# A change to a kernel

A Trainium2 kernel in Tile for eight cores. Each change is traced through the code before it is run; then its result is given, and at the end why.

## The inputs

From the reference program:

~~~python
D_MODEL = 1024
BATCH = 1
SEQ = 256
DEPTH = 2
HEAD_DIM = 64
H_A = 4
H_B = 4
H_C = 8
D_MIX = (H_A + H_B + H_C) * HEAD_DIM
IDX_HEADS = 8
IDX_DIM = 64
TOPK_MAX = 256
DILATIONS = ((128, 1), (512, 4), (2048, 16))
Q_BLOCK = 128
D_FF = 2816
N_MOD = 9
IN_COLS = 3 * D_MIX + IDX_HEADS * IDX_DIM + IDX_DIM + IDX_HEADS
EPS = 1e-6
kernel_name = 'hybrid_dsa_stickbreak_dilated_macaron_adaln'
_drawn_inputs = setup_float32
def setup_float32(seed: int = 0) -> dict:
    key = jax.random.key(0)
    ks = jax.random.split(key, 24)
    f32 = jnp.float32
    L, D = DEPTH, D_MODEL
    def nrm(k, shape, scale):
        return jax.random.normal(k, shape, f32) * scale
    def gain(k, shape):
        return 1.0 + 0.05 * jax.random.normal(k, shape, f32)
    return {
        'x': nrm(ks[0], (BATCH, SEQ, D), 1.0),
        'c': nrm(ks[1], (BATCH, D), 1.0),
        'w_ada': nrm(ks[2], (L, D, N_MOD * D), 0.5 * D ** -0.5),
        'b_ada': nrm(ks[3], (L, N_MOD * D), 0.02),
        'norm_ffn1': gain(ks[4], (L, D)),
        'w_gate1': nrm(ks[5], (L, D, D_FF), D ** -0.5),
        'w_up1': nrm(ks[6], (L, D, D_FF), D ** -0.5),
        'w_down1': nrm(ks[7], (L, D_FF, D), D_FF ** -0.5),
        'norm_mix': gain(ks[8], (L, D)),
        'w_in': nrm(ks[9], (L, D, IN_COLS), D ** -0.5),
        'qn_a': gain(ks[10], (L, HEAD_DIM)),
        'kn_a': gain(ks[11], (L, HEAD_DIM)),
        'qn_c': gain(ks[12], (L, HEAD_DIM)),
        'kn_c': gain(ks[13], (L, HEAD_DIM)),
        'g_out': gain(ks[14], (L, D_MIX)),
        'w_out': nrm(ks[15], (L, D_MIX, D), D_MIX ** -0.5),
        'norm_ffn2': gain(ks[16], (L, D)),
        'w_gate2': nrm(ks[17], (L, D, D_FF), D ** -0.5),
        'w_up2': nrm(ks[18], (L, D, D_FF), D ** -0.5),
        'w_down2': nrm(ks[19], (L, D_FF, D), D_FF ** -0.5),
    }
def setup_float32(seed=0):
    import zlib
    import numpy as np
    out = dict(_drawn_inputs(seed))
    spreads = {}
    factors = {'norm_ffn1': 3.479,
     'qn_a': 6.543,
     'kn_a': 7.548,
     'qn_c': 5.5,
     'kn_c': 6.939,
     'norm_ffn2': 4.286}
    for name, (base, spread) in spreads.items():
        noise = np.random.default_rng([zlib.crc32(name.encode()), seed]).standard_normal(out[name].shape)
        drawn = base * np.exp(spread * noise) if base else spread * noise
        out[name] = jnp.asarray(drawn.astype(out[name].dtype))
    for name, factor in factors.items():
        out[name] = (out[name] * factor).astype(out[name].dtype)
    return out
def setup_inputs():
    return {k: jnp.asarray(v).astype(jnp.bfloat16) for k, v in setup_float32(0).items()}
~~~

## The kernel

This version passes the check below. Parts that the changes do not touch are left out, as marked.

~~~python
import contextlib
import numpy as np
import concourse.bass as bass
from concourse import mybir
BF = mybir.dt.bfloat16
H16 = mybir.dt.float16
F32 = mybir.dt.float32
I32 = mybir.dt.int32
ALU = mybir.AluOpType
ACT = mybir.ActivationFunctionType
AX = mybir.AxisListType
GROUPS = [list(range(8))]
# ... lines 13 to 78 left out
def _body(tc, ins, out):
    nc = tc.nc
    cn = {k: nc.inline_tensor(v, name="c_" + k) for k, v in _consts().items()}
    with contextlib.ExitStack() as es:
# ... lines 83 to 85 left out
        def mm_tile(shape, dt=F32, name="mm"):
            return ps.tile(shape, dt, name=name, tag="mm", bufs=6)
        def sm_tile(shape, dt=F32, name="sm"):
            return ps.tile(shape, dt, name=name, tag="sm", bufs=2)
        def tmp(shape, dt, name, bufs=1):
            return rot.tile(shape, dt, name=name, tag=name, bufs=bufs)
        def mm(*a, **k):
            return nc.tensor.matmul(*a, **k)
# ... lines 94 to 96 left out
        def start(dst, src, after=None):
            i = nc.sync.dma_start(out=dst, in_=src)
            if after is not None:
                tc.add_manual_dep(i.ins, after.ins.name, SYNC, reason="gate")
            if len(chain) >= DEPTH:
                tc.add_manual_dep(i.ins, chain[-DEPTH].ins.name, SYNC, reason="pace")
# ... lines 103 to 105 left out
        def issue(n=None, after=None):
            n = len(todo) if n is None else n
            for dst, src in todo[:n]:
                start(dst, src, after)
            del todo[:n]
        rows = pool.tile([64, 128], BF, name="rows")
        nc.vector.memset(rows[:], 0.0)
        ada = {0: pool.tile([128, 9216], BF, name="ada0"), 1: None}
        def load_ada(l, m0, m1):
            dma(ada[l][:, m0 * 1024:m1 * 1024], ins["w_ada"][l][:, m0 * 1024:m1 * 1024])
# ... lines 116 to 119 left out
        crow = pool.tile([1, 128], BF, name="crow")
        nc.sync.dma_start(out=crow[:], in_=ins["c"][:, :])
        scr = pool.tile([128, 1], F32, name="scr")
        scr2 = pool.tile([128, 1], F32, name="scr2")
        nc.vector.memset(scr[:], 0.0)
        one = pool.tile([1, 1], BF, name="one")
        nc.vector.memset(one[:], 1.0)
# ... lines 127 to 154 stand in the diff
                t = pool.tile([128, 8, 352], BF, name=f"{n}{l}{i}", tag=n, bufs=2)
                s = ins[f"{nm}{i}"][l].rearrange("(j p) f -> p j f", p=128)
                for a in range(2):
                    dma(t[:, 4 * a:4 * a + 4], s[:, 4 * a:4 * a + 4])
                r.append(t)
            return r
        def load_down(l, i):
            d = pool.tile([128, 3, 1024], BF, name=f"wd{l}{i}", tag="wd", bufs=2)
            for b in range(2):
                dma(d[:, b, :], ins[f"w_down{i}"][l][b * 128:b * 128 + 128, :])
            dma(d[0:96, 2, :], ins[f"w_down{i}"][l][256:352, :])
            return d
        def alloc_in(l):
            return (pool.tile([128, 8, 648], BF, name=f"wi{l}"), pool.tile([128, 8, 512], BF, name=f"wh{l}"))
        def load_in(l, part):
            w = ins["w_in"][l]
            ti, th = win[l]
            if part == 0:
                s = w[:, 768:1352].rearrange("(j p) f -> p j f", p=128)
                for a in range(4):
                    dma(ti[:, 2 * a:2 * a + 2, 0:512], s[:, 2 * a:2 * a + 2, 0:512])
            else:
                dma(ti[:, :, 576:648], w[:, 1280:1352].rearrange("(j p) f -> p j f", p=128))
                dma(ti[:, :, 512:576], w[:, bass.ds(hd * 64 + 1608, 64)].rearrange("(j p) f -> p j f", p=128))
                for dst, off, idx in ((0, 0, hd), (64, 2120, pid), (128, 256, hd), (192, 2632, pid),
                                      (256, 512, hd), (320, 1864, hd), (384, 3144, pid), (448, 1352, hd)):
                    dma(th[:, :, dst:dst + 64], w[:, bass.ds(idx * 64 + off, 64)].rearrange("(j p) f -> p j f", p=128))
        def load_out(l):
            t = pool.tile([128, 12, 128], BF, name=f"wo{l}")
            dma(t[0:64, 0:8], ins["w_out"][l][512:1024, :].rearrange("(k p) f -> p k f", p=64))
            dma(t[64:128, 0:8], ins["w_out"][l][0:512, :].rearrange("(k p) f -> p k f", p=64))
            dma(t[0:64, 8:12], ins["w_out"][l][0:256, :].rearrange("(k p) f -> p k f", p=64))
# ... lines 187 to 201 stand in the diff
        gsc = pool.tile([128, 3], F32, name="gsc")
        nc.vector.memset(gsc[:], 0.5)
        nc.vector.memset(gsc[:, 1:2], 1.0)
        wz = pool.tile([128, 512], H16, name="wz")
        nc.vector.memset(wz[:], 0.0)
        def warm(n):
            t = mm_tile([128, 512], name="warm")
            for i in range(n):
                mm(t[:], lhsT=ident16[:], rhs=wz[:], start=True, stop=True)
# ... lines 211 to 215 left out
        def gather(dst, src, stream):
            exchange(dst, src, stream, repeat="R p f -> S p R f")
        def a2a(dst, src, stream):
            exchange(dst, src, stream, rearrange="R p S f -> S p R f")
        md = {l: pool.tile([128, 9], F32, name=f"md{l}") for l in range(2)}
        gain = {l: pool.tile([128, 3], F32, name=f"gain{l}") for l in range(2)}
        gates = {l: pool.tile([128, 3], F32, name=f"gate{l}") for l in range(2)}
        def mods_send(l, ms, name):
            nm = len(ms)
            p = sm_tile([128, nm, 8], name="pm" + name)
            for i, m in enumerate(ms):
                for b in range(8):
                    mm(p[:, i, b:b + 1], lhsT=ada[l][:, m * 1024 + b * 128:m * 1024 + b * 128 + 128], rhs=cond[:], start=True, stop=True)
            ms_ = pool.tile([128, 8, nm], F32, name="ms" + name)
            nc.scalar.copy(ms_[:], p[:].rearrange("p m b -> p b m"))
            mr = pool.tile([128, 8, nm], F32, name="mr" + name)
            a2a(mr[:], ms_[:], "M")
            return mr
        def mods_recv(l, mr, nm, name, spans):
            red = pool.tile([128, nm], F32, name="red" + name)
            first = nc.vector.tensor_reduce(out=red[:], in_=mr[:].rearrange("p r m -> p m r"), axis=AX.X, op=ALU.add)
            o = 0
            for a, b in spans:
                nc.vector.tensor_add(md[l][:, a:b], red[:, o:o + b - a], colt[:, l * 9 + a:l * 9 + b])
                o += b - a
            return first
        def gain_cols(l, s0, s1):
            nc.vector.scalar_tensor_tensor(out=gain[l][:, s0:s1], in0=md[l][:, 3 * s0 + 1:3 * s1 - 1:3], scalar=1.0,
# ... lines 244 to 250 stand in the diff
        xT = [pool.tile([128, 128], F32, name=f"xT{h}") for h in range(2)]
        xp = sm_tile([128, 256], BF, name="xp")
        for h in range(2):
            nc.tensor.transpose(xp[:, h * 128:(h + 1) * 128], x0[:, h, :], identb[:])
# ... lines 255 to 273 stand in the diff
            st = sm_tile([128, 1], name="st")
# ... lines 275 to 285 stand in the diff
            rb = [None, None]
            def r_first(h):
                ms = tmp([128, 1], F32, "msf", 2)
                nc.vector.tensor_reduce(out=ms[:], in_=rcv[:, h, :, 130:132].bitcast(F32).rearrange("p k c -> p c k"), axis=AX.X, op=ALU.add)
                rc = tmp([128, 1], F32, "rcf", 2)
# ... lines 291 to 301 stand in the diff
                if rc is not None:
                    rp = sm_tile([128, 128], name="rp")
                    mm(rp[:], lhsT=rc[:].to_broadcast([128, 128]), rhs=identf[:], start=True, stop=True)
                    rb[h] = tmp([128, 128], F32, "rbf", 2)
                    nc.scalar.copy(rb[h][:], rp[:])
                bc = tmp([128, 2], F32, "bcol", 3)
                nc.vector.tensor_copy(bc[0:n, :], p[0:n, :, 128])
                t1 = tmp([128, 2, 128], F32, "t1", 3)
                nc.vector.tensor_mul(t1[0:n, 0, :], p[0:n, 0, 0:128], rb[h][0:n, :])
                sg = tmp([128, 128], F32, "sg", 3)
                nc.scalar.activation(sg[0:n, :], t1[0:n, 0, :], ACT.Silu, bias=bc[0:n, 0:1])
                nc.vector.tensor_mul(t1[0:n, 1, :], p[0:n, 1, 0:128], rb[h][0:n, :])
                flush()
                def fin_():
                    nc.vector.scalar_tensor_tensor(out=hid[h][0:n, b, :], in0=t1[0:n, 1, :], scalar=bc[0:n, 1:2],
                                                   in1=sg[0:n, :], op0=ALU.add, op1=ALU.mult)
                pend.append(fin_)
                return first
# ... lines 320 to 335 left out
            def finish(h, rs):
                if nxt is None:
                    def last():
                        po = mm_tile([128, 128], name="po")
                        mm(po[:], lhsT=xT[h][:], rhs=identf[:], start=True, stop=False)
                        for k in range(8):
                            mm(po[:], lhsT=rs[:, k, :], rhs=dgate[:], start=False, stop=(k == 7))
                        xo = tmp([128, 128], BF, "xo", 2)
                        nc.vector.tensor_copy(xo[:], po[:])
                        gather(fin[:, h], xo[:], "AB"[h])
                        nc.sync.dma_start(out=out[0, h * 128:(h + 1) * 128, :], in_=fin[:, h].rearrange("p r f -> p (r f)"))
                    return last, lambda: None
                nl, ns, nr = nxt
                box = []
                def a():
                    acc = mm_tile([128, 128], name="acc")
                    for k in range(8):
                        mm(acc[:], lhsT=ident16[:], rhs=rs[:, k, :], start=(k == 0), stop=(k == 7))
                    residual(acc[:], l, s, h)
                    box.append(x_first(nl, ns, h))
                def b():
                    x_send(box[0], h, nr)
                return a, b
# ... lines 359 to 370 stand in the diff
            post = hook() if hook else None
            block(1, 1)
# ... lines 373 to 387 stand in the diff
                if i == 0 or n < 128:
                    k = sum(x[2] == n for x in blocks)
                    nc.scalar.copy(bc[0:n, i:i + k], pb[0:n, i:i + k])
            bd = tmp([128, nb, 128], H16, "bd" + name)
# ... lines 392 to 411 stand in the diff
            hs = (slice(0, 128), slice(128, 256))
            def own(j):
                return rm[:, bass.ds(hf, 1), j, 0:128].rearrange("p o t -> p (o t)")
            def stats(h):
                ms[h] = tmp([128, 1], F32, "ms", 2)
                nc.vector.tensor_reduce(out=ms[h][:], in_=rm[:, h, :, 130:132].bitcast(F32).rearrange("p k c -> p c k"), axis=AX.X, op=ALU.add)
                rc[h] = tmp([128, 1], F32, "rc", 2)
                nc.gpsimd.tensor_tensor(out=rc[h][:], in0=ms[h][:], in1=phalf[:, 0:1], op=ALU.pow)
                e2[h] = tmp([128, 1], F32, "e2", 2)
                nc.vector.tensor_scalar(out=e2[h][:], in0=ms[h][:], scalar1=EPS, scalar2=None, op0=ALU.mult)
                rinv[h] = tmp([128, 1], F32, "rinv", 2)
                nc.vector.tensor_mul(rinv[h][:], ms[h][:], rc[h][:])
            def spread(h):
                rp = sm_tile([128, 256], name="rp2")
                mm(rp[:, 128:256], lhsT=rinv[h][:].to_broadcast([128, 128]), rhs=identf[:], start=True, stop=False, skip_group_check=True)
                mm(rp[:, 0:128], lhsT=rc[h][:].to_broadcast([128, 128]), rhs=identf[:], start=False, stop=True, skip_group_check=True)
                nc.scalar.copy(rib[:, hs[h]], rp[:, 128:256])
# ... lines 429 to 435 stand in the diff
                        mm(pqk[:, q, hs[h]], lhsT=th[:, j, q * 128:q * 128 + 128], rhs=rm[:, h, j, 0:128],
                           start=(h == 0 and q == 0 and j == 0), stop=False, skip_group_check=True)
            def proj_v(h):
                for j in range(8):
                    mm(pv[:, h, :], lhsT=rm[:, h, j, 0:128], rhs=th[:, j, 256:448], start=(h == 0 and j == 0), stop=False, skip_group_check=True)
            def rank1(dst, lhsT, rhs):
                mm(dst, lhsT=lhsT, rhs=rhs, start=False, stop=True, skip_group_check=True)
            KK = tmp([128, 256], H16, "KK")
            ki2 = tmp([128, 256], H16, "ki2")
            QK = tmp([128, 2, 256], H16, "QK")
# ... lines 446 to 453 stand in the diff
                sqk = tmp([128, 2, 128], F32, "sqk", 2)
                nc.scalar.activation(sqk[:], pqk[:, :, hs[h]], ACT.Square)
                return sqk
            def norm1(h, sqk):
                pn = sm_tile([128, 4], name="pn")
                for q in range(2):
                    mm(pn[:, 2 * q:2 * q + 2], lhsT=sqk[:, q, :], rhs=blk[:], start=True, stop=True)
                nv = tmp([128, 4], F32, "nv", 2)
                nc.vector.tensor_scalar(out=nv[:], in0=pn[:], scalar1=1.0 / 64, scalar2=e2[h][:], op0=ALU.mult, op1=ALU.add)
                nr = tmp([128, 4], F32, "nr", 2)
                nc.gpsimd.tensor_tensor(out=nr[:], in0=nv[:], in1=phalf[:, 0:4], op=ALU.pow)
                return nr
            def norm2(h, nr):
                nk2 = tmp([128, 4, 64], F32, "nk2", 2)
                nc.scalar.copy(nk2[:], nr[:].unsqueeze(2).to_broadcast([128, 4, 64]))
                pnb = sm_tile([128, 2, 128], name="pnb")
                for q in range(2):
                    mm(pnb[:, q, :], lhsT=nk2[:, 2 * q:2 * q + 2, :].rearrange("p a b -> p (a b)"), rhs=identf[:], start=True, stop=True)
                nb = tmp([128, 2, 128], F32, "nb", 2)
                if h == 0:
                    nc.scalar.mul(nb[:, 0, :], pnb[:, 0, :], gam[:, l:l + 1])
                    nc.scalar.copy(nb[:, 1, :], pnb[:, 1, :])
                else:
# ... lines 477 to 507 stand in the diff
                for j in range(8):
                    mm(pqi[b // 2][:, b % 2, :], lhsT=ti[:, j, b * 128:b * 128 + 128], rhs=own(j), start=(b % 2 == 0 and j == 0), stop=False, skip_group_check=True)
            def bias_qi(b):
# ... lines 511 to 545 stand in the diff
                for g in range(2):
                    for q in range(2):
                        ksrc = (ki2 if q == 0 else KK)[64 * q:64 * q + 64, :]
# ... lines 549 to 556 stand in the diff
            nc.vector.tensor_add(S[:], psc[:], idxmask[:])
            qbr = tmp([128, 128], F32, "qbr")
            nc.scalar.copy(qbr[0:64, :], pqb[0:64, :])
            qb = tmp([128, 128], H16, "qb")
            nc.gpsimd.tensor_tensor(out=qb[0:64, :], in0=qbr[0:64, :], in1=rbq[0:64, bass.ds(hf * 128, 128)], op=ALU.mult)
            def topk():
# ... lines 563 to 569 left out
                        nc.vector.match_replace(out=nwk[:], in_to_replace=m8[:], in_values=wk[:], imm_value=-3.0e38)
                        wk = nwk
                        yield None
            tk = topk()
            def step(n):
                r = None
# ... lines 576 to 582 stand in the diff
            pz = mm_tile([128, 256], name="pz")
            mm(pz[:], lhsT=ident16[:], rhs=maskb[:], start=True, stop=False)
            mm(pz[:], lhsT=qb[0:64, :], rhs=KK[0:64, ::-1], start=False, stop=True)
            tz = tmp([128, 256], F32, "tz")
            nc.scalar.activation(tz[:], pz[:], ACT.Tanh, scale=1.0 / 16)
            uu = tmp([128, 256], F32, "uu")
            nc.gpsimd.tensor_scalar(out=uu[:], in0=tz[:], scalar1=-0.5, scalar2=0.5, op0=ALU.mult, op1=ALU.add)
# ... lines 590 to 592 left out
            rank1(pv[:, 1, :], rib[0:1, hs[1]], br[:, 0:192])
            raw = tmp([128, 2, 128], F32, "raw")
            nc.scalar.mul(raw[:, 0, :], pqk[:, 0, hs[1]], gam[:, l:l + 1])
            nc.scalar.copy(raw[:, 1, :], pqk[:, 1, hs[1]])
# ... lines 597 to 599 left out
            nc.vector.tensor_tensor_scan(out=pp[:, 1:257], data0=uu[:], data1=uu[:], initial=1.0, op0=ALU.mult, op1=ALU.bypass)
            ab = tmp([128, 256], H16, "ab")
# ... lines 602 to 612 left out
            pay = tmp([128, 264], H16, "payo")
# ... lines 614 to 691 left out
            poaq = sm_tile([128, 64], name="poaq")
            for b in range(2):
                mm(poaq[:], lhsT=pta[b][:], rhs=V[:, b, 0:64], start=(b == 0), stop=(b == 1))
            poa = mm_tile([128, 64], name="poa")
# ... lines 696 to 698 left out
            pay2 = tmp([128, 68], H16, "pay2")
            nc.scalar.activation(sqo[:], poaq[:], ACT.Square, scale=rls[:, 3:4], accum_out=sto[:, 3:4])
            nc.vector.scalar_tensor_tensor(out=pay2[:, 0:64], in0=poa[:], scalar=gcol[:, 2 + l:3 + l], in1=rlbs[:], op0=ALU.mult, op1=ALU.mult)
            nc.vector.scalar_tensor_tensor(out=pay2[:, 64:68].bitcast(F32), in0=sto[:, 3:4].to_broadcast([128, 2]), scalar=EPS / 4,
                                           in1=hmask[:], op0=ALU.add, op1=ALU.mult)
            od = pool.tile([128, 8, 68], H16, name=f"od{l}", tag="od")
            gather(od[:].bitcast(I32), pay2[:].bitcast(I32), "B")
            table(ACT.Silu)
            if post:
                post()
            warm(4)
            so = tmp([128, 6], F32, "so")
            ro = tmp([128, 6], F32, "ro")
# ... lines 712 to 766 stand in the diff
        fin = pool.tile([128, 2, 8, 128], BF, name="fin")
        nop = (lambda: None, lambda: None)
        gcol = pool.tile([128, 4], F32, name="gcol")
        gam = pool.tile([128, 2], F32, name="gam")
        for dst, off, idx in ((0, 512, pid), (64, 256, hd)):
            nc.scalar.dma_start(out=rows[32:34, dst:dst + 64], in_=ins["g_out"][:, bass.ds(idx * 64 + off, 64)])
        for dst in (0, 64):
            nc.scalar.dma_start(out=rows[34:36, dst:dst + 64], in_=ins["g_out"][:, bass.ds(hd * 64, 64)])
        for i, n in enumerate(("qn_a", "qn_c", "kn_a", "kn_c")):
# ... lines 776 to 782 stand in the diff
                nc.vector.tensor_copy(gcol[:], rt2[:, 0:4])
# ... lines 784 to 790 stand in the diff
        def hook0b():
            mrd = mods_send(0, [5, 6, 7, 8], "d")
            def post():
                mods_recv(0, mrd, 4, "d", ((5, 9),))
                gain_cols(0, 2, 3)
                gate_cols(0, 1, 3)
            return post
        mrc = []
        def hook1a():
# ... lines 800 to 811 stand in the diff
                maskb = load_const("maskb", [128, 256], cn["maskb"][bass.ds(hf, 1)].rearrange("o p f -> (o p) f"), H16)
                biasc = load_const("biasc", [128, 2, 384], cn["biasc"][bass.ds(pid, 1)].rearrange("o p s f -> (o p) s f"), H16)
                biasa = load_const("biasa", [128, 2, 256], cn["biasa"][bass.ds(pid, 1)].rearrange("o p s f -> (o p) s f"), H16)
                load_ada(0, 5, 7)
                load_ada(0, 7, 9)
                wo[0] = load_out(0)
                gu[0, 2] = load_gu(0, 2)
                wd[0, 2] = load_down(0, 2)
                ada[1] = pool.tile([128, 9216], BF, name="ada1")
                for m in range(0, 9, 2):
                    load_ada(1, m, min(m + 2, 9))
                n1 = len(todo)
                gu[1, 1] = load_gu(1, 1)
                wd[1, 1] = load_down(1, 1)
                win[1] = alloc_in(1)
                load_in(1, 1)
                load_in(1, 0)
                wo[1] = load_out(1)
            else:
                gu[1, 2] = load_gu(1, 2)
# ... lines 832 to 841 stand in the diff
~~~

## The check

Each version is built for the chip and then run in the instruction-level simulator with its race detector on. The run must end, and the outputs must be finite and agree with the reference within bounds. A version can fail by a data race, a semaphore race, a deadlock, NaN or inf, wrong values, a read of memory that it has not written, or a refusal by the build. The simulator fills memory that was never written with NaN and refuses most reads of bytes that still belong to an earlier tile. Tile gives a tile its slot at its first write; tiles of one tag take their slots in the order in which the code first writes them, while other ready work may be reordered; a deadlock over slots is found when the kernel is built.

## Change 1, to the kernel above

~~~diff
--- before.py
+++ after.py
@@ -127,28 +127,25 @@
         def table(fn):
             nc.scalar.activation(scr2[:], scr[:], fn)
         table(ACT.Silu)
-        for m in (0, 1, 3):
+        for m in (0, 1):
             load_ada(0, m, m + 1)
         issue()
-        pid = nc.partition_id()
-        hf = pid % 2
-        hd = pid // 2
+        for i, n in enumerate(("norm_ffn1", "norm_mix", "norm_ffn2")):
+            nc.scalar.dma_start(out=rows[18 + 2 * i:20 + 2 * i, :], in_=ins[n][:, :])
+        ident16 = pool.tile([128, 128], H16, name="ident16")
+        identb = pool.tile([128, 128], BF, name="identb")
         identf = pool.tile([128, 128], F32, name="identf")
-        nc.scalar.dma_start(out=identf[:], in_=cn["identf"][:, :])
+        nc.sync.dma_start(out=ident16[:], in_=cn["ident16"][:, :])
         x0 = pool.tile([128, 2, 128], BF, name="x0")
         dma(x0[:], ins["x"][0].rearrange("(h p) f -> p h f", p=128))
         bada = ins["b_ada"].rearrange("l (m c) -> (l m) c", c=1024)
-        nc.scalar.dma_start(out=rows[0:18, :], in_=bada[:, bass.ds(pid * 128, 128)])
+        pidp = nc.gpsimd.partition_id()
+        nc.gpsimd.dma_start(out=rows[0:18, :], in_=bada[:, bass.ds(pidp * 128, 128)])
         pc_ = sm_tile([128, 1], name="pcond")
         mm(pc_[:], lhsT=crow[:], rhs=one[:], start=True, stop=True)
         cond = pool.tile([128, 1], H16, name="cond")
         nc.scalar.activation(cond[:], pc_[:], ACT.Silu)
-        for i, n in enumerate(("norm_ffn1", "norm_mix", "norm_ffn2")):
-            nc.scalar.dma_start(out=rows[18 + 2 * i:20 + 2 * i, :], in_=ins[n][:, :])
-        ident16 = pool.tile([128, 128], H16, name="ident16")
-        identb = pool.tile([128, 128], BF, name="identb")
-        nc.vector.tensor_copy(identb[:], identf[:])
-        nc.vector.tensor_copy(ident16[:], identf[:])
+        nc.vector.tensor_copy(identb[:], ident16[:])
         def load_gu(l, i):
             r = []
             for n, nm in (("wg", "w_gate"), ("wu", "w_up")):
@@ -187,15 +184,17 @@
             return t
         gu, wd, win, wo = {}, {}, {}, {}
         gu[0, 1] = load_gu(0, 1)
-        issue()
+        issue(3)
+        pid = nc.partition_id()
+        hf = pid % 2
+        hd = pid // 2
         wd[0, 1] = load_down(0, 1)
-        load_ada(0, 2, 3)
-        load_ada(0, 4, 5)
+        load_ada(0, 2, 5)
         win[0] = alloc_in(0)
         load_in(0, 1)
         load_in(0, 0)
         blk = load_const("blk", [128, 2], cn["blk"][:, :], F32)
-        cst = pool.tile([128, 1], F32, name="cst")
+        cst = pool.tile([128, 1], BF, name="cst")
         nc.vector.memset(cst[:], 1.0 / 1024)
         phalf = pool.tile([128, 8], F32, name="phalf")
         nc.vector.memset(phalf[:], -0.5)
@@ -244,7 +243,7 @@
                                            in1=colt[:, 18 + 2 * s0 + l:17 + 2 * s1 + l:2], op0=ALU.add, op1=ALU.mult)
         def gate_cols(l, s0, s1):
             nc.vector.tensor_mul(gates[l][:, s0:s1], md[l][:, 3 * s0 + 2:3 * s1:3], gsc[:, s0:s1])
-        mra = mods_send(0, [0, 1, 3], "a")
+        mra = mods_send(0, [0, 1], "a")
         PW = 132
         def col_pay():
             return tmp([128, PW], H16, "pay", 4)
@@ -255,19 +254,20 @@
         rt = sm_tile([128, 32], BF, name="rt")
         nc.tensor.transpose(rt[:], rows[0:32, :], identb[0:32, 0:32])
         colt = pool.tile([128, 32], F32, name="colt")
+        sq0 = []
         for h in range(2):
             nc.vector.tensor_copy(xT[h][:], xp[:, h * 128:(h + 1) * 128])
+            sq0.append(tmp([128, 128], BF, "sq", 2))
+            nc.scalar.activation(sq0[h][:], xT[h][:], ACT.Square)
         nc.vector.tensor_copy(colt[:], rt[:])
+        nc.vector.tensor_copy(identf[:], ident16[:])
         pay0 = [col_pay() for _ in range(2)]
         def x_first(l, s, h):
             pay = col_pay()
-            sq = tmp([128, 128], F32, "sq", 2)
+            sq = tmp([128, 128], BF, "sq", 2)
             nc.scalar.activation(sq[:], xT[h][:], ACT.Square)
             nc.vector.tensor_scalar(out=pay[:, 0:128], in0=xT[h][:], scalar1=gain[l][:, s:s + 1], scalar2=None, op0=ALU.mult)
-            if s == 0:
-                nc.vector.tensor_copy(pay[:, 128:130], md[l][:, 0:4:3])
-            else:
-                nc.vector.tensor_copy(pay[:, 128:130], md[l][:, 3 * s:3 * s + 1].to_broadcast([128, 2]))
+            nc.vector.tensor_copy(pay[:, 128:130], md[l][:, 3 * s:3 * s + 1].to_broadcast([128, 2]))
             return pay, sq
         def x_send(ctx, h, rcv):
             pay, sq = ctx
@@ -275,11 +275,17 @@
             mm(st[:], lhsT=sq[:], rhs=cst[:], start=True, stop=True)
             nc.vector.tensor_scalar(out=pay[:, 130:132].bitcast(F32), in0=st[:], scalar1=EPS / 8, scalar2=None, op0=ALU.add)
             gather(rcv[:, h].bitcast(I32), pay[:].bitcast(I32), "AB"[h])
+        sh = {}
+        def shift_cols(l):
+            p = pool.tile([128, 2], H16, name=f"shp{l}")
+            nc.vector.tensor_copy(p[:], md[l][:, 3:4].to_broadcast([128, 2]))
+            sh[l] = pool.tile([128, 8, 2], H16, name=f"sh{l}")
+            gather(sh[l][:].bitcast(I32), p[:].bitcast(I32), "M")
         def new_rcv(l, s):
             return pool.tile([128, 2, 8, PW], H16, name=f"rcv{l}{s}", tag=f"rcv{s}")
         def residual(p, l, s, h):
             nc.vector.scalar_tensor_tensor(out=xT[h][:], in0=p, scalar=gates[l][:, s:s + 1], in1=xT[h][:], op0=ALU.mult, op1=ALU.add)
-        def ffn(l, i, s, rcv, nxt, prev, loads=(0, 0), hook=None):
+        def ffn(l, i, s, rcv, nxt, prev, loads=(0, 0), hook=None, pre=None):
             wg, wu = gu[l, i]
             d = wd[l, i]
             hid = [tmp([128, 3, 128], H16, "hid", 2) for _ in range(2)]
@@ -291,11 +297,13 @@
                 nc.gpsimd.tensor_tensor(out=rc[:], in0=ms[:], in1=phalf[:, 0:1], op=ALU.pow)
                 return rc
             pend = []
-            def block(h, b, rc=None):
+            def block(h, b, rc=None, mid=None):
                 o, n = MB[b]
                 p = mm_tile([128, 2, 129], name="pgu")
                 first = None
                 for q, w in enumerate((wg, wu)):
+                    if q and mid:
+                        mid()
                     for j in range(8):
                         x = mm(p[0:n, q, :], lhsT=w[:, j, o:o + n], rhs=rcv[:, h, j, 0:129], start=(j == 0), stop=(j == 7))
                         first = first or x
@@ -359,12 +367,13 @@
             rc = r_first(0)
             issue(loads[0], block(0, 0, rc))
             prev[0]()
-            block(0, 1)
-            prev[1]()
+            block(0, 1, None, prev[1])
             block(0, 2)
             if nxt is None:
                 dgate = tmp([128, 128], H16, "dgate")
                 nc.vector.tensor_scalar(out=dgate[:], in0=ident16[:], scalar1=gates[l][:, s:s + 1], scalar2=None, op0=ALU.mult)
+            if pre:
+                pre[0]()
             fA = finish(0, down(0))
             rc = r_first(1)
             issue(loads[1], block(1, 0, rc))
@@ -373,15 +382,16 @@
             if post:
                 post()
             fA[0]()
-            block(1, 2)
-            fA[1]()
+            block(1, 2, None, fA[1])
+            if pre:
+                pre[1]()
             return finish(1, down(1))
-        def bias_cols(l, rcv, blocks, name):
+        def bias_cols(l, blocks, name):
             nb = len(blocks)
             pb = mm_tile([128, nb], name="pb")
             for i, (w, o, n) in enumerate(blocks):
                 for j in range(8):
-                    mm(pb[0:n, i:i + 1], lhsT=w[:, j, o:o + n], rhs=rcv[:, 0, j, 129:130],
+                    mm(pb[0:n, i:i + 1], lhsT=w[:, j, o:o + n], rhs=sh[l][:, j, 0:1],
                        start=(j == 0 and i == 0), stop=(j == 7), skip_group_check=True)
             bc = tmp([128, nb], F32, "bc" + name)
             for i, (w, o, n) in enumerate(blocks):
@@ -392,20 +402,27 @@
             for i, (w, o, n) in enumerate(blocks):
                 nc.vector.tensor_scalar(out=bd[0:n, i, :], in0=ident16[0:n, :], scalar1=bc[0:n, i:i + 1], scalar2=None, op0=ALU.mult)
             return bd
-        def bias_row(l, rcv, parts):
+        def bias_row(l, parts):
             br = tmp([1, 200], H16, "brow")
             p = mm_tile([1, 200], name="pbr")
             d0 = 0
             for i, (w, o, n) in enumerate(parts):
                 for j in range(8):
-                    mm(p[:, d0:d0 + n], lhsT=rcv[:, 0, j, 129:130], rhs=w[:, j, o:o + n],
+                    mm(p[:, d0:d0 + n], lhsT=sh[l][:, j, 0:1], rhs=w[:, j, o:o + n],
                        start=(j == 0 and i == 0), stop=(j == 7), skip_group_check=True)
                 d0 += n
             nc.scalar.copy(br[:, 0:d0], p[:, 0:d0])
             return br
-        def mix(l, rcv, rm, nxt, prev, loads, loads2, hook, hook2):
+        def bias_kq(l, box):
             ti, th = win[l]
-            ms, rc, rinv, e2, rb = ([None, None] for _ in range(5))
+            box.append(bias_cols(l, ((th, 0, 128), (th, 128, 128), (ti, 512, 128), (th, 448, 64)), "k"))
+        def bias_vi(l, box):
+            ti, th = win[l]
+            box.append(bias_row(l, ((th, 256, 192), (ti, 640, 8))))
+            box.append(bias_cols(l, [(ti, b * 128, 128) for b in range(4)], "i"))
+        def mix(l, rm, nxt, prev, bias, loads, loads2, hook, hook2):
+            ti, th = win[l]
+            ms, rc, rinv, e2, pkk = ([None, None] for _ in range(5))
             rib = tmp([128, 256], H16, "rib")
             rbq = tmp([128, 256], F32, "rbq")
             rib_q = rib[:, bass.ds(hf * 128, 128)]
@@ -429,7 +446,9 @@
                 nc.scalar.copy(rbq[:, hs[h]], rp[:, 0:128])
             def proj_kk(h):
                 for j in range(8):
-                    mm(pkk[:, hs[h]], lhsT=ti[:, j, 512:640], rhs=rm[:, h, j, 0:128], start=(h == 0 and j == 0), stop=False, skip_group_check=True)
+                    x = mm(pkk[h][:], lhsT=ti[:, j, 512:640], rhs=rm[:, h, j, 0:128], start=(j == 0), stop=False, skip_group_check=True)
+                    if h == 1 and j == 0:
+                        issue(loads, x)
             def proj_qk(h, qs=(0, 1)):
                 for q in qs:
                     for j in range(8):
@@ -446,8 +465,8 @@
             Q1, K1 = QK[:, 0, :], QK[:, 1, :]
             V = tmp([128, 2, 192], H16, "V")
             def evac_kk(h):
-                nc.vector.tensor_mul(KK[:, hs[h]], pkk[:, hs[h]], rbq[:, hs[h]])
-                nc.vector.tensor_mul(ki2[0:64, hs[h]], pkk[64:128, hs[h]], rbq[64:128, hs[h]])
+                nc.vector.tensor_mul(KK[:, hs[h]], pkk[h][:], rbq[:, hs[h]])
+                nc.vector.tensor_mul(ki2[0:64, hs[h]], pkk[h][64:128, :], rbq[64:128, hs[h]])
             def evac_v(h):
                 nc.scalar.mul(V[:, h, :], pv[:, h, :], rc[h][:])
             def norm0(h):
@@ -477,31 +496,33 @@
                     nc.scalar.copy(nb[:], pnb[:])
                 return nb
             table(ACT.Exp)
-            bd = bias_cols(l, rcv, ((th, 0, 128), (th, 128, 128), (ti, 512, 128), (th, 448, 64)), "k")
-            br = bias_row(l, rcv, ((th, 256, 192), (ti, 640, 8)))
-            prev[0]()
+            pkk[0] = mm_tile([128, 128], name="pkk")
+            proj_kk(0)
+            stats(0)
             pqk = mm_tile([128, 2, 256], name="pqk")
             proj_qk(0)
-            stats(0)
+            spread(0)
+            prev[0]()
             prev[1]()
-            pkk = mm_tile([128, 256], name="pkk")
-            proj_kk(0)
-            spread(0)
-            bi = bias_cols(l, rcv, [(ti, b * 128, 128) for b in range(4)], "i")
+            if not bias:
+                bias_kq(l, bias)
+                bias_vi(l, bias)
+            bd, br, bi = bias
+            rank1(pkk[0][:], bd[:, 2, :], rib[:, hs[0]])
+            evac_kk(0)
             for q in range(2):
                 rank1(pqk[:, q, hs[0]], bd[:, q, :], rib[:, hs[0]])
-            rank1(pkk[:, hs[0]], bd[:, 2, :], rib[:, hs[0]])
             sqA = norm0(0)
             pv = mm_tile([128, 2, 192], name="pv")
             proj_v(0)
             rank1(pv[:, 0, :], rib[0:1, hs[0]], br[:, 0:192])
             nrA = norm1(0, sqA)
-            evac_kk(0)
             evac_v(0)
-            for j in range(8):
-                x = mm(pkk[:, hs[1]], lhsT=ti[:, j, 512:640], rhs=rm[:, 1, j, 0:128], start=False, stop=False, skip_group_check=True)
-                if j == 0:
-                    issue(loads, x)
+            nbA = norm2(0, nrA)
+            nc.vector.tensor_mul(QK[:, :, hs[0]], pqk[:, :, hs[0]], nbA[:])
+            warm(3)
+            pkk[1] = mm_tile([128, 128], name="pkk")
+            proj_kk(1)
             stats(1)
             pqi = [mm_tile([128, 2, 128], name="pqi") for _ in range(2)]
             def proj_qi(b):
@@ -511,35 +532,29 @@
                 rank1(pqi[b // 2][:, b % 2, :], bi[:, b, :], rib_q)
             proj_qi(0)
             proj_qi(1)
-            spread(1)
             pwi = sm_tile([128, 8], name="pwi")
             for j in range(8):
                 mm(pwi[:], lhsT=own(j), rhs=ti[:, j, 640:648], start=(j == 0), stop=False)
+            spread(1)
             proj_qi(2)
-            mm(pwi[:], lhsT=rib[0:1, bass.ds(hf * 128, 128)], rhs=br[:, 192:200], start=False, stop=True)
-            rank1(pkk[:, hs[1]], bd[:, 2, :], rib[:, hs[1]])
+            rank1(pkk[1][:], bd[:, 2, :], rib[:, hs[1]])
+            evac_kk(1)
             bias_qi(0)
             bias_qi(1)
-            proj_qi(3)
-            bias_qi(2)
-            bias_qi(3)
+            qi = tmp([128, 4, 128], H16, "qi")
+            nc.scalar.copy(qi[:, 0:2], pqi[0][:])
+            mm(pwi[:], lhsT=rib[0:1, bass.ds(hf * 128, 128)], rhs=br[:, 192:200], start=False, stop=True)
             wsel = tmp([128, 8], F32, "wsel")
             nc.vector.tensor_copy(wsel[:], pwi[:])
             wdg = tmp([128, 8, 128], H16, "wdg")
             for h in (5, 7):
                 nc.gpsimd.tensor_scalar(out=wdg[:, h, :], in0=ident16[:], scalar1=wsel[:, h:h + 1], scalar2=None, op0=ALU.mult)
-            evac_kk(1)
-            qi = tmp([128, 4, 128], H16, "qi")
-            nc.scalar.copy(qi[:, 0:2], pqi[0][:])
+            proj_qi(3)
+            bias_qi(2)
+            bias_qi(3)
+            nc.scalar.copy(qi[:, 2:4], pqi[1][:])
             for h in (0, 2, 1, 3, 4, 6):
                 nc.vector.tensor_scalar(out=wdg[:, h, :], in0=ident16[:], scalar1=wsel[:, h:h + 1], scalar2=None, op0=ALU.mult)
-            nc.scalar.copy(qi[:, 2:4], pqi[1][:])
-            nbA = norm2(0, nrA)
-            pqb = sm_tile([128, 128], name="pqb")
-            for j in range(8):
-                mm(pqb[0:64, :], lhsT=th[:, j, 448:512], rhs=own(j), start=(j == 0), stop=False)
-            mm(pqb[0:64, :], lhsT=bd[0:64, 3, 0:64], rhs=rib[0:64, bass.ds(hf * 128, 128)], start=False, stop=True)
-            nc.vector.tensor_mul(QK[:, :, hs[0]], pqk[:, :, hs[0]], nbA[:])
             rl = tmp([128, 8, 256], H16, "rl")
             for gp in range(2):
                 pr = [mm_tile([128, 2, 256], name="pr") for _ in range(2)]
@@ -549,8 +564,11 @@
                         mm(pr[q][:, g, :], lhsT=qi[64 * q:64 * q + 64, 2 * gp + g, :], rhs=ksrc, start=True, stop=True)
                 nc.vector.tensor_scalar(out=rl[:, 4 * gp:4 * gp + 3:2, :], in0=pr[0][:], scalar1=0.0, scalar2=None, op0=ALU.max)
                 nc.scalar.activation(rl[:, 4 * gp + 1:4 * gp + 4:2, :], pr[1][:], ACT.Relu)
-            proj_qk(1, (0,))
-            psc = mm_tile([128, 256], name="psc")
+            pqb = sm_tile([128, 128], name="pqb")
+            for j in range(8):
+                mm(pqb[0:64, :], lhsT=th[:, j, 448:512], rhs=own(j), start=(j == 0), stop=False)
+            mm(pqb[0:64, :], lhsT=bd[0:64, 3, 0:64], rhs=rib[0:64, bass.ds(hf * 128, 128)], start=False, stop=True)
+            psc = sm_tile([128, 256], name="psc")
             for i, h in enumerate((0, 2, 1, 3, 4, 6, 5, 7)):
                 mm(psc[:], lhsT=wdg[:, h, :], rhs=rl[:, h, :], start=(i == 0), stop=(i == 7))
             S = tmp([128, 256], F32, "S")
@@ -576,7 +594,7 @@
                 for _ in range(n):
                     r = next(tk)
                 return r
-            proj_qk(1, (1,))
+            proj_qk(1)
             for q in range(2):
                 rank1(pqk[:, q, hs[1]], bd[:, q, :], rib[:, hs[1]])
             sqB = norm0(1)
@@ -712,55 +730,59 @@
             y3 = [tmp([128, 3, 128], H16, "y3", 2) for _ in range(2)]
             pyc = [mm_tile([128, 128], name="pyc") for _ in range(2)]
             pyb = [mm_tile([128, 128], name="pyb") for _ in range(2)]
+            pya = [mm_tile([128, 128], name="pya") for _ in range(2)]
             nc.vector.tensor_reduce(out=so[:, 0:4], in_=oc[:, :, 256:264].bitcast(F32).rearrange("p k c -> p c k"), axis=AX.X, op=ALU.add)
-            nc.vector.tensor_reduce(out=so[:, 4:6], in_=od[:, :, 64:68].bitcast(F32).rearrange("p k c -> p c k"), axis=AX.X, op=ALU.add)
-            for h in range(2):
-                nc.gpsimd.tensor_tensor(out=ro[:, h:6:2], in0=so[:, h:6:2], in1=phalf[:, 0:3], op=ALU.pow)
-            pyt, xs = [None, None], []
+            nc.gpsimd.tensor_tensor(out=ro[:, 0:4], in0=so[:, 0:4], in1=phalf[:, 0:4], op=ALU.pow)
             def heads_cb(h):
                 for k in range(8):
                     mm(pyc[h][:], lhsT=oc[0:64, k, hs[h]], rhs=wo[l][0:64, k, :], start=(k == 0), stop=(k == 7))
                     if k % 2 == 0:
                         mm(pyb[h][:], lhsT=oc[64:128, k + h, 0:128], rhs=wo[l][64:128, 4 + k // 2, :], start=(k == 0), stop=(k == 6))
             def heads_a(h):
-                pya = [mm_tile([128, 128], name="pya") for _ in range(2)]
                 for kk in range(4):
                     for t in range(2):
                         w = wo[l][0:64, 8 + kk, :] if t == 0 else wo[l][64:128, kk, :]
-                        x = mm(pya[t][64 * t:64 * t + 64, :], lhsT=od[64 * t:64 * t + 64, 2 * kk + h, 0:64], rhs=w, start=(kk == 0), stop=(kk == 3))
+                        x = mm(pya[h][64 * t:64 * t + 64, :], lhsT=od[64 * t:64 * t + 64, 2 * kk + h, 0:64], rhs=w, start=(kk == 0), stop=(kk == 3))
+                return x
+            def scale_cb(h):
                 nc.scalar.mul(y3[h][:, 0, :], pyc[h][:], ro[:, h:h + 1])
                 nc.vector.tensor_scalar(out=y3[h][:, 1, :], in0=pyb[h][:], scalar1=ro[:, 2 + h:3 + h], scalar2=None, op0=ALU.mult)
-                nc.vector.tensor_scalar(out=y3[h][0:64, 2, :], in0=pya[0][0:64, :], scalar1=ro[0:64, 4 + h:5 + h], scalar2=None, op0=ALU.mult)
-                nc.scalar.mul(y3[h][64:128, 2, :], pya[1][64:128, :], ro[64:128, 4 + h:5 + h])
-                return x
-            def join(h):
-                pyt = mm_tile([128, 128], name="pyt")
-                for g in range(3):
-                    mm(pyt[:], lhsT=y3[h][:, g, :], rhs=ident16[:], start=(g == 0), stop=(g == 2))
-                residual(pyt[:], l, 1, h)
+            pyt = [None, None]
+            def join(h, gs):
+                for g in gs:
+                    mm(pyt[h][:], lhsT=y3[h][:, g, :], rhs=ident16[:], start=(g == 0), stop=(g == 2))
             heads_cb(0)
+            heads_cb(1)
+            nc.vector.tensor_reduce(out=so[:, 4:6], in_=od[:, :, 64:68].bitcast(F32).rearrange("p k c -> p c k"), axis=AX.X, op=ALU.add)
+            nc.gpsimd.tensor_tensor(out=ro[:, 4:6], in0=so[:, 4:6], in1=phalf[:, 0:2], op=ALU.pow)
+            for h in range(2):
+                scale_cb(h)
             heads_a(0)
-            heads_cb(1)
-            join(0)
+            x = heads_a(1)
+            issue(loads2, x)
+            for h in range(2):
+                pyt[h] = sm_tile([128, 128], name="pyt")
+                join(h, (0, 1))
+            nc.vector.tensor_scalar(out=y3[0][:, 2, :], in0=pya[0][:], scalar1=ro[:, 4:5], scalar2=None, op0=ALU.mult)
+            nc.scalar.mul(y3[1][:, 2, :], pya[1][:], ro[:, 5:6])
+            join(0, (2,))
+            join(1, (2,))
+            residual(pyt[0][:], l, 1, 0)
             c0 = x_first(nxt[0], nxt[1], 0)
-            issue(loads2, heads_a(1))
+            residual(pyt[1][:], l, 1, 1)
             x_send(c0, 0, nxt[2])
-            join(1)
             c1 = x_first(nxt[0], nxt[1], 1)
             if hook2:
                 hook2()
             x_send(c1, 1, nxt[2])
             warm(2)
-        mods_recv(0, mra, 3, "a", ((0, 2), (3, 4)))
+        x = mods_recv(0, mra, 2, "a", ((0, 2),))
+        issue(2, x)
         gain_cols(0, 0, 1)
         rcv = new_rcv(0, 0)
-        sq0 = []
-        for h in range(2):
-            sq0.append(tmp([128, 128], F32, "sq", 2))
-            nc.scalar.activation(sq0[h][:], xT[h][:], ACT.Square)
         for h in range(2):
             nc.vector.tensor_scalar(out=pay0[h][:, 0:128], in0=xT[h][:], scalar1=gain[0][:, 0:1], scalar2=None, op0=ALU.mult)
-            x = nc.vector.tensor_copy(pay0[h][:, 128:130], md[0][:, 0:4:3])
+            x = nc.vector.tensor_copy(pay0[h][:, 128:130], md[0][:, 0:1].to_broadcast([128, 2]))
             x_send((pay0[h], sq0[h]), h, rcv)
         issue(None, x)
         warm(6)
@@ -776,7 +798,7 @@
             c0 = 64 * (i % 2)
             nc.scalar.dma_start(out=rows[36 + 2 * (i // 2):38 + 2 * (i // 2), c0:c0 + 64], in_=ins[n][:, :])
         def hook0():
-            mrb = mods_send(0, [2, 4], "b")
+            mrb = mods_send(0, [2, 3, 4], "b")
             rt2 = sm_tile([128, 32], BF, name="rt2")
             nc.tensor.transpose(rt2[:], rows[32:64, :], identb[32:64, 32:64])
             def post():
@@ -784,7 +806,8 @@
                 colt2 = tmp([128, 4], F32, "colt2")
                 nc.vector.tensor_copy(colt2[:], rt2[:, 4:8])
                 nc.vector.scalar_tensor_tensor(out=gam[:], in0=colt2[:, 0:2], scalar=0.125, in1=colt2[:, 2:4], op0=ALU.mult, op1=ALU.mult)
-                mods_recv(0, mrb, 2, "b", ((2, 3), (4, 5)))
+                mods_recv(0, mrb, 3, "b", ((2, 5),))
+                shift_cols(0)
                 gain_cols(0, 1, 2)
                 gate_cols(0, 0, 1)
             return post
@@ -800,12 +823,15 @@
             mrc.append(mods_send(1, list(range(9)), "c"))
         def hook1():
             mods_recv(1, mrc[0], 9, "c", ((0, 9),))
+            shift_cols(1)
             gain_cols(1, 0, 3)
             gate_cols(1, 0, 3)
         end = nop
         for l in range(2):
             rm = new_rcv(l, 1)
-            end = ffn(l, 1, 0, rcv, (l, 1, rm), end, (0, 0) if l == 0 else (6, 8), hook0 if l == 0 else None)
+            bias = []
+            end = ffn(l, 1, 0, rcv, (l, 1, rm), end, (0, 0) if l == 0 else (4, 8), hook0 if l == 0 else None,
+                      None if l == 0 else (lambda: bias_kq(1, bias), lambda: bias_vi(1, bias)))
             if l == 0:
                 hmask = load_const("hmask", [128, 2], cn["hmask"][bass.ds(pid, 1)].rearrange("o p f -> (o p) f"), F32)
                 idxmask = load_const("idxmask", [128, 256], cn["idxmask"][bass.ds(hf, 1)].rearrange("o p f -> (o p) f"), F32)
@@ -832,10 +858,10 @@
                 wd[1, 2] = load_down(1, 2)
                 n1 = None
             rcv2 = new_rcv(l, 2)
-            mix(l, rcv, rm, (l, 2, rcv2), end, n1, 4 if l == 0 else 0, hook0b if l == 0 else None, hook1a if l == 0 else None)
+            mix(l, rm, (l, 2, rcv2), end, bias, n1, 4 if l == 0 else 0, hook0b if l == 0 else None, hook1a if l == 0 else None)
             if l == 0:
                 rcv = new_rcv(1, 0)
-                end = ffn(0, 2, 2, rcv2, (1, 0, rcv), nop, (5, 6), hook1)
+                end = ffn(0, 2, 2, rcv2, (1, 0, rcv), nop, (6, 7), hook1)
             else:
                 end = ffn(1, 2, 2, rcv2, None, nop)
                 end[0]()
~~~

### Trace

1. The hunks, in order.
 - Setup: ada loads 0,1 only; `identf` DMA replaced by an `ident16` DMA plus copies; bias rows by a gpsimd DMA with `pidp`; `issue(3)`; `pid` created later; `load_ada(0, 2, 5)`; `cst` BF.
 - Mods: `mods_send(0, [0, 1], "a")`; `sq` becomes BF; `sq0` and `identf` computed earlier; the s==0 payload loses its column-3 extra.
 - New `shift_cols`, `sh`, gathered on stream "M".
 - `ffn`: `mid` inside `block`, `pre` hooks.
 - `bias_cols`/`bias_row` read `sh`; `bias_kq`/`bias_vi` fill a list.
 - `mix`: `pkk` becomes two tiles, order changed, `psc` in tag sm, `pqb` later.
 - Tail: `pya` one tile per half holding both t, `pyt` in sm, `ro` in two steps.
 - Main: columns (0,2) and (2,5), load counts (4,8) and (6,7).

2. Identities. Does anything read `identf` before `nc.vector.tensor_copy(identf[:], ident16[:])`? The transposes `xp` and `rt` use `identb`, copied from `ident16`. In the printed code the broadcasting matmuls with `identf` stand in `r_first`'s block, `spread` and `norm2`, all later. Casting 0/1 from fp16 to bf16 or fp32 is exact and runs on VectorE, so no DMA cast arises, provided `cn["ident16"]` is an fp16 constant. `_consts` lies in lines left out, so its key and dtype cannot be read.

3. Rows. `rows[0:18]` comes over the gpsimd queue with a gpsimd register, `rows[18:24]` over scalar, and the memset fills the rest; `rt` transposes rows 0 to 31. All writes precede the transpose in the code, and Tile orders them. `pid` is first used in `load_in`, called after the new definition; `load_gu` uses none.

4. Queue `todo` at the start: x0 (1) plus `load_gu` (2+2) is 5. `issue(3)` sends x0 and wg. `xp` reads x0 after that. The two wu DMAs go out by `issue(2, x)`, with x the first `tensor_reduce` of `mods_recv`, before `ffn`. That reduce needs ada 0 and 1, sent by the first `issue()`, so the gate holds no loop. `load_ada(0,2,5)` is covered by `issue(None, x)` before `hook0`.

5. Columns. Pass "a" writes md 0:2, which `gain_cols(0,0,1)` (column 1) and `pay0` (column 0) need. `hook0` sends [2,3,4], `mods_recv` span (2,5) takes 3 of 3 reduced columns. Column 3 exists before `shift_cols(0)`, column 4 before `gain_cols(0,1,2)`, column 2 before the gate. For l=1, span (0,9) precedes `shift_cols(1)`. The gathered shape: `p` bitcasts to [128,1] I32, `sh` [128,8,2] to [128,8,1]. `rcv` column 128 still holds the shift, and column 129 has no remaining reader in the printed code.

6. Loads for layer 1. After n1, todo holds gu 4, wd 3, part 1: 1+1+8=10, part 0: 4, wo 3. `loads2=4` sends gu. `ffn(0,2)` sends 6+7=13, exactly wd and part 1. `ffn(1,1)` sends 4 at `block(0, 0, rc)`, exactly part 0. `bias_kq` at `pre[0]` needs part 1, and `bias_vi` at `pre[1]` reads `ti` 0:512, part 0: both issued earlier. The remaining 8 covers wo's 3.

7. `mid`. In `block(0, 1, None, prev[1])` the q=0 group of `p` has ended when `x_send` writes `st` in another bank (sm). The q=1 start clears bits of finished columns only. `prev[1]` fills the half that `r_first(1)` reads later.

8. `mix` order. Before `prev`, only `rm[:, 0]` is read (`proj_kk(0)`, `stats(0)`, `proj_qk(0)`); its gather was `fA[1]`, now inside `block(1, 2, ...)`. `rm[:, 1]` and `own(j)` come after `prev[1]()`. Does each `pkk[h]` start its group? `start=(j == 0)` on its own bank, so yes; `rank1` ends it, then `evac_kk`. `pqk` fills a whole bank (2x256x4 = 2048 B) with one start at h=0; the h=1 columns are untouched and bit-clear, so they overwrite. The reordering into `proj_qk(1)` keeps that.

9. Tag mm in `mix`, 6 slots: pkk0, pqk, acc, pb, pbr, pb, pv, warm, pkk1, pqi0, pqi1. Long-lived are pqk and pv; pkk0 frees at `evac_kk(0)`, and acc, the pb tiles and pbr at their evacuations. Peak with pkk1 and two pqi is 5. The four pr tiles need pkk1 and pqi freed: `evac_kk(1)` and the `qi` copies come before them. No cycle.

10. Tag sm, 2 slots: rp2, st, pn, pnb, pwi, rp2, pqb, psc. `pwi` stays open until `rib` half 1 exists, which needs the second rp2. That takes the other slot, freed from `pnb` by `nc.scalar.copy`/`mul` into `nb`. rp2 then frees by its copies, so `pwi` closes. `pqb` frees at `qbr`, `psc` at `S`, neither needing a third sm tile.

11. Tail slots: pyc x2, pyb x2, pya x2 is 6 of 6; pyt x2 fills sm. `join(h, (0, 1))` waits on `scale_cb`, the last join on pya and on no new slot. `st` comes after `residual(pyt[0])`, which frees a slot. Indices of `ro`: 0,1 / 2,3 / 4,5, matching `so`.

12. Does `pya[h][64 * t:64 * t + 64, :]` break a bank rule? t=0 runs rows 0-63 to partitions 0-63, t=1 rows 64-127 to 64-127, interleaved, one bank. A start clears only the quadrants written, so sums survive. The Trainium skill's PSUM page states that different column tiles may write one bank on disjoint partitions, but also that different row tiles may not access one bank together; its measured collision was within one bank × quadrant. Here the pair differs in both row and column tile, quadrants 0,1 against 2,3. Under the blanket row-tile wording this is a conflict; under the measured quadrant wording it is not. The former code used two banks. The printed facts leave this the open risk.

13. dtypes. `sq` and `cst` are both BF, and 1/1024 is exact; rounding squares to bf16 over sums of 128 moves the mean far below a percent. No write to PSUM is narrow apart from the existing transposes.

14. Weighing: no stale read, slot cycle or wrong index follows. The riskiest new access is the `pya[h]` pair; disjoint quadrants, and starts that clear only written quadrants, close it by measurement though not by the vendor's broad sentence. The forecast is a pass, with a bank conflict as the main alternative.

Verdict before the run: it passes the check (chance of passing: 64 in 100).

### Result

The version passed the check.

## Why change 1 passed

A near version read memory that it had not written, or went out of bounds:

~~~text
concourse.bass_interp.WorkerFailure: Worker process crashed during simulation: 1 (exit code 1), 2 (exit code 1), 4 (exit code 1), 7 (exit code 1), 8 (exit code 1)
Worker 1 raised RuntimeError: Attempt to read data for sbuf tensor pay_206 (id: 40) accessed memory that's partially uninitialized
(The other workers' errors are in this exception's `raised`, and on stderr.)
~~~

From that version to this one:

~~~diff
--- before.py
+++ after.py
@@ -268,6 +268,5 @@
             nc.scalar.activation(sq[:], xT[h][:], ACT.Square)
             nc.vector.tensor_scalar(out=pay[:, 0:128], in0=xT[h][:], scalar1=gain[l][:, s:s + 1], scalar2=None, op0=ALU.mult)
-            if s != 1:
-                nc.vector.tensor_copy(pay[:, 128:129], md[l][:, 3 * s:3 * s + 1])
+            nc.vector.tensor_copy(pay[:, 128:130], md[l][:, 3 * s:3 * s + 1].to_broadcast([128, 2]))
             return pay, sq
         def x_send(ctx, h, rcv):
@@ -448,5 +447,5 @@
             def proj_kk(h):
                 for j in range(8):
-                    x = mm(pkk[h][:], lhsT=ti[:, j, 512:640], rhs=rm[:, h, j, 0:128], start=(j == 0), stop=False)
+                    x = mm(pkk[h][:], lhsT=ti[:, j, 512:640], rhs=rm[:, h, j, 0:128], start=(j == 0), stop=False, skip_group_check=True)
                     if h == 1 and j == 0:
                         issue(loads, x)
@@ -784,5 +783,5 @@
         for h in range(2):
             nc.vector.tensor_scalar(out=pay0[h][:, 0:128], in0=xT[h][:], scalar1=gain[0][:, 0:1], scalar2=None, op0=ALU.mult)
-            x = nc.vector.tensor_copy(pay0[h][:, 128:129], md[0][:, 0:1])
+            x = nc.vector.tensor_copy(pay0[h][:, 128:130], md[0][:, 0:1].to_broadcast([128, 2]))
             x_send((pay0[h], sq0[h]), h, rcv)
         issue(None, x)
~~~

The payload tile is `[128, 132]` fp16 and `gather(rcv[:, h].bitcast(I32), pay[:].bitcast(I32), "AB"[h])` sends all of it, so 66 int32 words per partition must be written. Columns 0 to 127 come from `tensor_scalar`, 130 and 131 from the fp32 statistic. Word 64, columns 128 and 129, depends on one copy.

In the near version `pay0[h][:, 128:129]` left column 129 unwritten, and `x_first` wrote only `128:129`, or nothing there when `s` is 1. Its run stopped with "Attempt to read data for sbuf tensor pay_206 ... partially uninitialized". The message names the tile, not the reader; in the printed code the only reader of `pay` is the gather, which takes the whole tile.

The compute readers take `0:129` and `130:132` of the received tile, so column 129 feeds no arithmetic and the values would not show the gap. The rule deciding it comes from the message and the check's text: a `gather`'s read of unwritten bytes is refused, even when no later value depends on them.

Here both copies write `128:130` with `.to_broadcast([128, 2])`, for every `s`, so the words sent are complete.

The trace in hindsight. The forecast was right, but no step tested what `gather` reads from `pay`: step 5 asked only about readers of received "column 129", and the send of the source column went unexamined.

Step 14 is false in "close it by measurement": the clean different-quadrant runs paired two different engines. For two TensorE row tiles only a same-quadrant failure is reported, while the vendor's sentence forbids one bank outright. The simulator passed the `pya[h]` pair; that doubt stays open on a chip, not run.

Step 2 rested on the left-out `_consts`; the pass shows the build and the values agree. The load counts in steps 4 and 6 recount correctly. Step 1 is wrong that `identf` is "computed earlier": its fill moves later, from a DMA in the setup to a copy behind `colt`; step 2 checks the readers against that copy, so nothing rested on the slip.

To carry over. When a change drops or narrows a column of a payload, check that every byte of the slice handed to the exchange is still written, for each value of `s`, not only the columns that compute reads.
